# Hybrid layer: bidirectional state-space scan, latent attention, merge, FFN, final norm

A Trainium2 kernel in Tile, and a series of changes to it. Each change is traced through the code, then its result is given.

The kernel runs one transformer-like layer in sections: normalisation and projections, a convolution with a chunked scan in both directions, attention over eight heads, a gated merge, and an FFN that computes its block products with seven multiplications in place of eight. Each fp32 operand of `mm3` is split into a float32r high part and a low part, and `mm3` adds three matmuls into one PSUM tile. DRAM tiles such as `y2_d` carry results between sections, and `x1_d` and `bt_d` carry them within the last section. The last section takes most of its SBUF space from tag `u` with `NU` = 80 slots, and `run` walks a list of FFN and down-projection steps whose loads and splits are traced ahead of their matmuls. Semaphore waits come from the recorded accesses to each tile, so the order in which the code traces writes and reads decides what waits for what.

## The inputs

The reference program's inputs, by name, type and shape:

~~~text
x: float32 [1, 1024, 1024]
c: float32 [1, 1024]
ctx: float32 [1, 256, 1024]
c_ctx: float32 [1024]
w_ada: float32 [1, 1024, 6144]
b_ada: float32 [1, 6144]
w_norm_mix: float32 [1, 1024]
w_in: float32 [1, 1024, 7680]
w_q_norm: float32 [1, 256]
w_uq: float32 [1, 256, 1536]
w_kv_norm: float32 [1, 128]
w_ukv: float32 [1, 128, 2048]
conv_w: float32 [1, 5, 3072]
conv_b: float32 [1, 3072]
dt_bias: float32 [1, 2, 32]
a_log: float32 [1, 2, 32]
d_skip: float32 [1, 32]
w_ssd_norm: float32 [1, 2048]
w_o_mla: float32 [1, 1024, 1024]
w_o_ssd: float32 [1, 2048, 1024]
w_out: float32 [1, 1024, 1024]
w_norm_ffn: float32 [1, 1024]
w_ffn_in: float32 [1, 1024, 5632]
w_ffn_down: float32 [1, 2816, 1024]
w_norm_final: float32 [1024]
~~~

## The kernel

This version passes the check below. Parts that the changes do not touch are left out, as marked.

~~~python
import math
from contextlib import ExitStack
import numpy as np
import concourse.bass as bass
import concourse.tile as tile
from concourse import mybir
from concourse._compat import with_exitstack
F32 = mybir.dt.float32
F32R = mybir.dt.float32r
BF16 = mybir.dt.bfloat16
AF = mybir.ActivationFunctionType
ALU = mybir.AluOpType
AX = mybir.AxisListType
PSUM = bass.MemoryType.PSUM
DRAM = bass.MemoryType.DRAM
P = 128
D = 1024
T = 1024
TCX = 256
NT = T // P
NC = NT + TCX // P
TA = T + TCX
KD = D // P
EPS = 1e-6
GRID_W = 64
H = 8
ROPE = 64
ATTN_SCALE = (128 + 64) ** -0.5
DIN = 2048
G = 4
R = 8
HD = 64
NST = 128
FF = 2816
NFF = FF // P
THETA = 10000.0
C_WMIX, C_WFFN, C_WFIN, C_WQN, C_WKVN = 0, 8, 16, 24, 26
C_CONVW, C_CONVB, C_WSSD, C_BADA, C_C, C_DSK = 27, 147, 171, 187, 235, 251
C_N = 267
K_ID, K_ONE, K_SEL2, K_UP, K_LO, K_CK, K_SK, K_CS = 0, 128, 256, 258, 386, 514, 770, 1026
K_N = 1026 + 2048
R_X, R_B = 0, 512
RA_N = 640
R_BT, R_CT, R_XD, R_SZ = 0, 128, 256, 768
RB_N = 1280
NU, NW, NE = 80, 20, 4
ZG_A, ZG_B, ZG_C, ZG_D, ZG_E = 0, 2, 5, 6, 0
@with_exitstack
def hybrid_layer(ctx, tc, ins, out):
    nc = tc.nc
    V, S, GP, PE, SY = nc.vector, nc.scalar, nc.gpsimd, nc.tensor, nc.sync
    def pool(name, bufs=1, space=None, side=None, es=ctx):
        kw = {"reuse_waits": "tile"}
        if space is not None:
            kw["space"] = space
        if space == DRAM:
            kw = {"space": DRAM}
        if side is not None:
            kw["side"] = side
        return es.enter_context(tc.tile_pool(name=name, bufs=bufs, **kw))
# ... lines 61 to 64 left out
    xT_d = dr.tile([KD, P, T], F32, name="xT_d")
    mq_d = [dr.tile([4, P, TA], F32, name=f"mq_d{s}") for s in "hl"]
    csT_d = dr.tile([NT, 64, P], F32, name="csT_d")
    ra_d = [dr.tile([NC, P, RA_N], F32, name=f"ra_d{g}") for g in range(G)]
    rb_d = [dr.tile([NT, P, RB_N], F32, name=f"rb_d{g}") for g in range(G)]
    sb_d = [[dr.tile([P, 512], F32, name=f"sb_d{g}_{c}") for c in range(NT)] for g in range(G)]
    sf_d = [dr.tile([P, 512], F32, name=f"sf_d{g}") for g in range(G)]
    gT_d = [dr.tile([P, T], F32, name=f"gT_d{k}") for k in range(16)]
    oT_d = [dr.tile([P, T], F32, name=f"oT_d{k}") for k in range(H)]
    x1_d = [dr.tile([P, T], F32, name=f"x1_d{k}") for k in range(KD)]
    bt_d = [[dr.tile([P, 512], F32, name=f"bt_d{i}_{j}") for j in range(NFF // 2)] for i in range(7)]
    y2_d = [dr.tile([4, P, T], F32, name=f"y2_d{k}") for k in range(G)]
    kc = cp.tile([P, K_UP], F32, name="kc")
    cols = cp.tile([P, C_N], F32, name="cols")
# ... lines 79 to 83 left out
    epsc = cp.tile([P, 1], F32, name="epsc")
    V.memset(epsc, EPS)
    modt = cp.tile([P, 6, KD, 2], F32, name="modt")
    a1 = cp.tile([P, KD, 2], F32, name="a1")
    a2 = cp.tile([P, KD], F32, name="a2")
    def wload(src, scale=None):
        n = src.shape[-1]
        raw = wp.tile([P, n], F32, tag="wr", name="wraw", bufs=2)
        hi = wp.tile([P, n], F32R, tag="wh", name="whi", bufs=4)
        lo = wp.tile([P, n], F32R, tag="wl", name="wlo", bufs=4)
# ... lines 94 to 112 left out
    def wnext(ahead=2):
        i = wpos[0]
        wpos[0] += 1
        while len(wtiles) < min(i + 1 + ahead, len(wseq)):
            n, j, sc = wseq[len(wtiles)]
            wtiles.append(wload(ins[n][j], sc))
        return wtiles[i]
    def mm3(ps, sh, sl, mh, ml, first, last, more=False):
        PE.matmul(ps, lhsT=sh, rhs=mh, start=first, stop=False, skip_group_check=more)
        PE.matmul(ps, lhsT=sh, rhs=ml, start=False, stop=False, skip_group_check=more)
        PE.matmul(ps, lhsT=sl, rhs=mh, start=False, stop=last, skip_group_check=more)
    def bc3(ap, n):
        return ap.unsqueeze(2).to_broadcast([ap.shape[0], ap.shape[1], n])
    def hs(hf):
        return slice(hf * 512, hf * 512 + 512)
    def ada_cols(j, hf, pa, pc):
        S.activation(rows, pa, AF.Copy)
        for q in range(4):
            PE.matmul(pc[:, 2 * q : 2 * q + 2], lhsT=rows[:, q * P : q * P + P], rhs=sel2, start=True, stop=True)
        o = C_BADA + 8 * j + 4 * hf
        V.tensor_tensor(modt[:, j, 4 * hf : 4 * hf + 4], pc[:, 0:8].rearrange("p (b v) -> p b v", v=2),
                        bc3(cols[:, o : o + 4], 2), ALU.add)
# ... lines 135 to 146 left out
    def steps(it, n):
        for _ in range(n):
            if next(it, 0) == 0:
                return
    esH = ExitStack()
    hp = pool("hT", side="right", es=esH)
    hT = [[hp.tile([P, T], F32R, name=f"hT{s}{k}") for k in range(KD)] for s in "hl"]
    esHc = ExitStack()
    hcp = pool("hcT", side="right", es=esHc)
    hcT = [[hcp.tile([P, TCX], F32R, name=f"hcT{s}{k}") for k in range(KD)] for s in "hl"]
    esD = ExitStack()
    dp = pool("dtp", es=esD)
    dt_t = dp.tile([P, NC, 64], F32, name="dt_t")
    cs_t = dp.tile([P, NC, 64], F32, name="cs_t")
    wst_t = dp.tile([P, NC, 64], F32, name="wst_t")
    dec_t = dp.tile([P, NC, 64], F32, name="dec_t")
    lc = dp.tile([P, KD, 32], F32, name="lc")
    rows = dp.tile([P, 512], F32, name="rows")
    msk = dp.tile([P, 2 * P], F32, name="msk")
# ... lines 166 to 171 left out
    cs_ = ap_.tile([P, 16], F32, name="cs_")
# ... lines 173 to 177 left out
    def wada(src):
        na[0] += 1
        w = wp.tile([P, 1024], F32, tag=("wh", "wl")[na[0] % 2], name="wada", bufs=4)
        SY.dma_start(w, src)
        return w
    def ada_in(j, ps, wtile):
        return ada_steps(j, wtile, [ps.tile([P, 512], F32, tag="pa", name="pa", bufs=2) for _ in range(2)],
                         ps.tile([P, 512], F32, tag="pc", name="pc", bufs=1))
    def xraw(t):
        xr = ap_.tile([P, D], F32, tag="xr", name="xr", bufs=6)
        SY.dma_start(xr, ins["ctx"][(t - NT) * P : (t - NT + 1) * P] if t >= NT else ins["x"][t * P : t * P + P])
        return xr
    def xkeep(xr, xs):
        for q in range(2):
            pt = psA.tile([P, 512], F32, tag="ptx", name="ptx", bufs=2)
            for b in range(4):
                k = q * 4 + b
                PE.transpose(pt[:, b * P : b * P + P], xr[:, k * P : k * P + P], ident)
            S.activation(xs[:, q * 4 : q * 4 + 4], pt.rearrange("p (b l) -> p b l", l=P), AF.Copy)
    def xstore(t, xs):
        SY.dma_start(xT_d[:, :, t * P : t * P + P].rearrange("k p l -> p k l"), xs)
    def xscale(xr):
        st = ap_.tile([P, 2], F32, tag="st", name="st", bufs=12)
        sq = ap_.tile([P, D], BF16, tag="xsq", name="xsq", bufs=1)
        S.activation(sq, xr, AF.Square, accum_out=st[:, 0:1])
        S.activation(st[:, 1:2], st[:, 0:1], AF.Sqrt, scale=1.0 / D, bias=epsc)
        V.reciprocal(st[:, 1:2], st[:, 1:2])
        V.tensor_scalar(xr, xr, st[:, 1:2], None, ALU.mult)
    def modulated(hf, xn):
        n = len(xn) * P
        v = 0 if hf < 2 else 1
        for k in range(KD):
            pt = psA.tile([P, 512], F32, tag="pt", name="pt", bufs=3)
            for i, x_ in enumerate(xn):
                PE.transpose(pt[:, i * P : i * P + P], x_[:, k * P : k * P + P], ident)
            hf32 = ap_.tile([P, 512], F32, tag="hf32", name="hf32", bufs=2)
# ... lines 214 to 228 left out
    for t in range(4):
        xs_t.append(xp.tile([P, KD, P], F32, name=f"xs{t}"))
# ... lines 231 to 241 left out
    ck = bp.tile([P, NT, 32], F32, name="ck")
    sk = bp.tile([P, NT, 32], F32, name="sk")
    dtb = bp.tile([P, 64], F32, name="dtb")
    nega = bp.tile([P, 64], F32, name="nega")
    dr_ = bp.tile([P, NC, 64], F32, name="dr_")
    w1 = bp.tile([P, NC, 64], F32, name="w1")
    def misc_tile(t):
        c0 = 0 if t < NT else 256
        n = 512 - c0
        pm = psB.tile([P, 512], F32, tag="pm", name="pm", bufs=2)
# ... lines 252 to 259 left out
        mt = bp.tile([P, 512], F32, tag="mt", name="mt", bufs=3)
        st = bp.tile([P, 2], F32, tag="stb", name="stb", bufs=3)
        junk = bp.tile([P, 256], F32, tag="junkb", name="junkb", bufs=1)
# ... lines 263 to 274 left out
        if t < NT:
            r4 = bp.tile([P, 4, 32], F32, tag="r4", name="r4", bufs=2)
# ... lines 277 to 288 left out
    def misc_out(t, mt):
        b0 = 0 if t < NT else 2
        pt = psB.tile([P, 4, P], F32, tag="pt", name="ptb", bufs=1)
        for b in range(b0, 4):
            PE.transpose(pt[:, b, :], mt[:, b * P : b * P + P], ident)
        of = bp.tile([P, 4, P], F32, tag="of", name="of", bufs=2)
        oh = bp.tile([P, 4, P], F32R, tag="oh", name="oh", bufs=2)
        ol = bp.tile([P, 4, P], F32R, tag="ol", name="ol", bufs=2)
# ... lines 297 to 319 left out
    def xprep(t):
        if t < NT:
            xs = ap_.tile([P, KD, P], F32, tag="xs", name="xs", bufs=1)
            xkeep(xn_t[t], xs)
            xstore(t, xs)
        xscale(xn_t[t])
    pend = [None]
    def misc(t):
        mt = misc_tile(t)
        if pend[0] is not None:
            misc_out(*pend[0])
        pend[0] = (t, mt)
# ... lines 332 to 350 left out
    UW = T + 4 + TCX + 4
    def proj_block(w, pps):
        wh, wl = w
        for k in range(KD):
            c = slice(k * P, k * P + P)
            for hf in range(2):
                mm3(pps[hf], wh[:, c], wl[:, c], hT[0][k][:, hs(hf)], hT[1][k][:, hs(hf)], k == 0, k == KD - 1)
    def xbc_mm(b):
        w = wnext()
        pps = [ps1.tile([P, 512], F32, tag="pp", name="pp", bufs=5) for _ in range(2)]
        proj_block(w, pps)
        if b < 20:
            ppc = ps1.tile([P, 512], F32, tag="pp", name="ppc", bufs=5)
            for k in range(KD):
                c = slice(k * P, k * P + P)
                mm3(ppc[:, 0:TCX], w[0][:, c], w[1][:, c], hcT[0][k], hcT[1][k], k == 0, k == KD - 1)
            pps.append(ppc)
        return pps
# ... lines 369 to 383 left out
    pcf = psB.tile([P, NC, 32], F32, tag="pm", name="pcf", bufs=2)
    pcb = psB.tile([P, NC, 32], F32, tag="pm", name="pcb", bufs=2)
# ... lines 386 to 389 left out
    for q in range(2):
        ptt = psB.tile([P, 5, 64], F32, tag="pm", name="ptt", bufs=2)
# ... lines 392 to 397 left out
    for q in range(2):
        pct = psB.tile([64, 4, P], F32, tag="pt", name="pct", bufs=1)
        for i in range(4):
            PE.transpose(pct[:, i, :], cs_t[:, q * 4 + i, :], ident)
        cst = bp.tile([64, 4, P], F32, tag="cst", name="cst", bufs=1)
# ... lines 403 to 405 left out
    esB.close()
    def h8(t_, dirn, g, t):
        o = dirn * 32 + g * R
        return t_[:, t, o : o + R]
    def v8(ap):
        return ap.rearrange("p (h q) -> p h q", q=HD)
    def weighted(g, t, dirn, xap):
        xw = sc.tile([P, 512], F32, tag="xw", name="xw", bufs=2)
        GP.tensor_tensor(v8(xw), v8(xap), bc3(h8(wst_t, dirn, g, t), HD), ALU.mult)
        return xw
    def chunk_state(g, t, dirn, s_prev, pst):
        sn = (s1p if dirn else sc).tile([P, 512], F32, tag=f"s{dirn}", name="sn", bufs=2)
        if s_prev is None:
            V.tensor_copy(sn, pst)
        else:
            GP.tensor_tensor(v8(sn), v8(s_prev), bc3(h8(dec_t, dirn, g, t), HD), ALU.mult)
            V.tensor_tensor(sn, sn, pst, ALU.add)
        return sn
    def split_lo(tag, src, lo=None):
        hi = s1p.tile([P, src.shape[-1]], F32R, tag=tag, name=tag, bufs=2)
        if lo is None:
            lo = src.bitcast(F32R)
        S.activation(hi, src, AF.Copy)
        V.tensor_tensor(lo, src, hi, ALU.subtract)
        return hi, lo
    def reverse_scan(g, new_ps):
# ... lines 432 to 434 left out
        def fetch(i):
            t, dirn = seq[i]
            if t not in cache or i > 3:
                xb = s1p.tile([P, RA_N], F32, tag="xb", name="xb", bufs=2)
                SY.dma_start(xb, ra_d[g][t])
                cache[t] = xb[:, R_X : R_X + 512], split_lo("bh", xb[:, R_B : R_B + P])
            xap, b_ = cache[t]
            xl = s1p.tile([P, 512], F32R, tag="xl", name="xl", bufs=2)
            return b_ + split_lo("xh", weighted(g, t, dirn, xap), xl)
# ... lines 444 to 455 left out
    with ExitStack() as es:
        p1 = pool("pc1", es=es)
        ps1b = pool("psC1b", space=PSUM, es=es)
        def ps_pt():
            return ps1b.tile([P, 512], F32, tag="pt", name="ptc", bufs=3)
        def xbc_conv(b, pps):
            nn = UW - 4 if b < 20 else T
            u = p1.tile([P, UW], F32, tag="u", name="u", bufs=2)
# ... lines 464 to 470 left out
            sv = p1.tile([P, UW - 4], F32, tag="sv", name="sv", bufs=2)
            def cw(j):
                o = C_CONVW + b * 5 + j
                return cols[:, o : o + 1]
# ... lines 475 to 479 left out
        def xbc_out(b, sv):
            sv3 = sv[:, 0:T].rearrange("p (c l) -> p c l", l=P)
            def trans(f_off, g):
                xt = p1.tile([P, NC, P], F32, tag="xt", name="xt", bufs=1)
# ... lines 484 to 493 left out
            def rb_store(off, src):
                SY.dma_start(rb_d[g][:, :, off : off + P].rearrange("c p f -> p c f"), src)
            if b < 16:
                g, bb = b // 4, b % 4
                trans(R_X + bb * P, g)
                xd = p1.tile([P, NT, P], F32, tag="xd", name="xd", bufs=1)
# ... lines 500 to 509 left out
        def ada_load():
            j, hf = halves[0]
            ws = []
            for k in range(KD):
                w = p1.tile([P, 512], F32, tag="wa2", name="wa2", bufs=8)
                S.dma_start(w, ins["w_ada"][j * KD + k][:, hs(hf)])
                ws.append(w)
            return ws
        def ada_half(ws):
            j, hf = halves.pop(0)
            pa = ps1.tile([P, 512], F32, tag="pp", name="pa", bufs=5)
            for k in range(KD):
                i = k % 4
                PE.matmul(pa[32 * i : 32 * i + 32, :], lhsT=lc[:, k, :], rhs=ws[k], start=k < 4, stop=k >= 4,
                          tile_position=(0, 32 * i))
            ada_cols(j, hf, pa, ps_pt())
# ... lines 526 to 570 left out
        for i in range(4):
            steps(scan, 3)
            steps(zg_steps(lambda: ps1.tile([P, 512], F32, tag="pp", name="pp", bufs=5),
                           lambda: p1.tile([P, T], F32, tag="xd", name="zt1", bufs=1)), 100)
# ... lines 575 to 577 left out
    with ExitStack() as es:
        p2 = pool("pc2", es=es)
        ps2 = pool("psC2", space=PSUM, es=es)
        def zg_all():
            for _ in range(28):
                yield from zg_steps(lambda: ps2.tile([P, 512], F32, tag="pp", name="pp2", bufs=3),
                                    lambda: p2.tile([P, T], F32, tag="zt", name="zt", bufs=1))
        zg = zg_all()
        def ld(tag, src, shape, bufs=2):
            t_ = p2.tile(shape, F32, tag=tag, name=tag, bufs=bufs)
            SY.dma_start(t_, src)
            return t_
        def load_in(i):
            g, t = i // NT, i % NT
            return dict(
                bc=ld("bc", rb_d[g][t][:, 0:R_XD], [P, R_XD], 4),
                cf=ld("cf", csT_d[t, g * R : g * R + R, :].partition_broadcast(P), [P, R, P]),
                cb=ld("cb", csT_d[t, 32 + g * R : 32 + g * R + R, :].partition_broadcast(P), [P, R, P]))
        def load_out(i, c):
            g, t = i // NT, i % NT
            c["sb"] = ld("sbt", sb_d[g][t], [P, 512])
            c["ra"] = ld("ra", ra_d[g][t], [P, RA_N])
            c["xz"] = ld("xz", rb_d[g][t][:, R_XD:RB_N], [P, RB_N - R_XD])
        def in_a(i, c):
# ... lines 602 to 604 left out
            c["xm"] = [p2.tile([P, 4, P], F32, tag="xm", name="xm", bufs=6) for _ in range(2)]
            for hh in range(2):
                h4 = slice(4 * hh, 4 * hh + 4)
                GP.tensor_tensor(c["xm"][hh], cf[:, h4, :], bc3(csf[:, h4], P), ALU.subtract)
            bT, cT = bc[:, R_BT : R_BT + P], bc[:, R_CT : R_CT + P]
            pg = ps2.tile([P, P], F32, tag="pg", name="pg", bufs=1)
            PE.matmul(pg, lhsT=bT, rhs=cT, start=True, stop=True)
            gw = p2.tile([P, 2, P], F32, tag="gw", name="gw", bufs=3)
# ... lines 613 to 615 left out
            for hh in range(2):
                xm = c["xm"][hh]
                for a in range(4):
                    h = 4 * hh + a
                    V.scalar_tensor_tensor(xm[:, a, :], cb[:, h, :], csb[:, h : h + 1], xm[:, a, :],
                                           ALU.subtract, ALU.min)
                S.activation(xm, xm, AF.Exp)
            ef = p2.tile([P, 2, 2, 2, P], F32, tag="ef", name="ef", bufs=3)
# ... lines 624 to 629 left out
        def in_b(i, c):
# ... lines 631 to 633 left out
            for hh in range(2):
                um = p2.tile([P, 4, P], F32, tag="um", name="um", bufs=3)
                GP.tensor_tensor(um, gw[:, 1:2, :].to_broadcast([P, 4, P]), bc3(dtb_[:, 4 * hh : 4 * hh + 4], P), ALU.mult)
                ums.append(um)
            for um, xm, hh in zip(ums, c["xm"], range(2)):
                for a in range(4):
# ... lines 640 to 642 left out
        def out_a(i, c, sf):
# ... lines 644 to 647 left out
            for hh in range(2):
                py = ps2.tile([P, 2, 2, P], F32, tag="py", name="py", bufs=2)
# ... lines 650 to 654 left out
            if t < NT - 1:
                pst = ps2.tile([P, 512], F32, tag="pst", name="pst", bufs=1)
# ... lines 657 to 662 left out
            pyd = ps2.tile([P, 4, P], F32, tag="pyd", name="pyd", bufs=1)
# ... lines 664 to 672 left out
        def out_b(i, c):
            yt = p2.tile([P, 2, 2, P], F32, tag="yt", name="yt", bufs=2)
            V.tensor_tensor(yt, c["ef"][:, :, 0], c["pyd"].rearrange("p (a j) l -> p a j l", j=2), ALU.add)
            GP.tensor_tensor(yt, yt, c["xz"][:, R_SZ - R_XD : RB_N - R_XD].rearrange("p (a j l) -> p a j l", j=2, l=P), ALU.mult)
            return yt.rearrange("p a j l -> p (a j) l")
        def chunk_end(i, yt):
            g, t = i // NT, i % NT
            SY.dma_start(y2_d[g][:, :, t * P : t * P + P].rearrange("j p l -> p j l"), yt)
        n = G * NT
        cs = {i: load_in(i) for i in range(2)}
# ... lines 683 to 690 left out
        for i in range(n):
            if i % NT == 0:
                sf = sc.tile([P, 512], F32, tag="s0", name="sf", bufs=2)
                SY.dma_start(sf, sf_d[i // NT])
            c = cs.pop(i)
            steps(zg, ZG_A)
# ... lines 697 to 708 left out
        steps(zg, 1000)
    esD.close()
    esH.close()
    with ExitStack() as es:
        pf = pool("pd0", es=es)
        p3 = pool("pd1", es=es)
        pv_ = pool("pd2", es=es)
        pe_ = pool("pd3", es=es)
        psD = pool("psD", space=PSUM, es=es)
        def load2(pl, j, n, name):
            r_ = []
            for s_ in range(2):
                t_ = pl[s_].tile([P, n], F32R, name=name + "hl"[s_])
                SY.dma_start(t_.bitcast(F32), mq_d[s_][j][:, 0:n])
                r_.append(t_)
            return r_
        ckv = load2((pf, pe_), 2, TA, "ckv")
        cq = [load2((pe_, pe_), b, T, f"cq{b}") for b in range(2)]
        cs4 = pe_.tile([P, T], F32, name="cs4")
        sn2 = pe_.tile([P, T], F32, name="sn2")
        SY.dma_start(cs4, ins["consts"][:, K_CS : K_CS + T])
        SY.dma_start(sn2, ins["consts"][:, K_CS + T : K_CS + 2 * T])
        krh, krl = load2((p3, p3), 3, TA, "kr")
        wk = wnext()
        wv = wnext(1)
        kk, qq, vv, uq, qrs = {}, {}, {}, {}, {}
        def head_q(h, hf):
            pair = h % 2 == 0
            if pair and hf == 0:
                uq[h // 2] = wnext(0)
            uh, ul = uq[h // 2]
            qh, ql = [p3.tile([P, 512], F32R, tag=n_, name=n_, bufs=2) for n_ in ("qh", "ql")]
            pq = psD.tile([P, T], F32, tag="sA", name="pq", bufs=2)
            for a in range(1 + pair):
                for k in range(2):
                    o = k * 384 + (a * 256 if a else (h % 2) * P)
                    c = slice(o, o + P)
                    mm3(pq[:, hs(a)], uh[:, c], ul[:, c], cq[k][0][:, hs(hf)], cq[k][1][:, hs(hf)], k == 0, k == 1)
            S.activation(qh, pq[:, 0:512], AF.Copy)
            V.tensor_tensor(ql, pq[:, 0:512], qh, ALU.subtract)
            if pair:
                pr_ = pq[:, 512:1024]
                rt = p3.tile([P, 512], F32, tag="rt", name="rt", bufs=1)
                rs = wp.tile([P, 512], F32, tag="wr", name="rs", bufs=2)
                V.tensor_tensor(rs, pr_, cs4[:, hs(hf)], ALU.mult)
                V.tensor_tensor(rt[0:64], pr_[64:128], sn2[64:128, hs(hf)], ALU.mult)
                V.tensor_tensor(rt[64:128], pr_[0:64], sn2[0:64, hs(hf)], ALU.mult)
                V.tensor_tensor(rs, rs, rt, ALU.add)
                qr = p3.tile([P, 2, 512], F32R, tag="qr", name="qr", bufs=2)
                for a in range(2):
                    S.activation(qr[:, a], rs, AF.Copy)
                    for i in (32 * a, 64 + 32 * a):
                        j = i + 32 - 64 * a
                        GP.tensor_tensor(qr[j : j + 32, a], rs[i : i + 32], qr[i : i + 32, a], ALU.subtract)
                qrs[hf] = qr
            qq[h, hf] = (qh, ql, qrs[hf][:, h % 2])
        def head_k(h):
            kh = p3.tile([P, TA], F32R, tag="kh", name="kh", bufs=2)
            kl = p3.tile([P, TA], F32R, tag="kl", name="kl", bufs=2)
            pk = psD.tile([P, T], F32, tag="sA", name="pk", bufs=2)
            pkc = psD.tile([P, TCX], F32, tag="sB", name="pkc", bufs=1)
            c = slice(h * P, h * P + P)
            for hf in range(2):
                mm3(pk[:, hs(hf)], wk[0][:, c], wk[1][:, c], ckv[0][:, hs(hf)], ckv[1][:, hs(hf)], True, True)
            mm3(pkc, wk[0][:, c], wk[1][:, c], ckv[0][:, T:TA], ckv[1][:, T:TA], True, True)
            S.activation(kh[:, 0:T], pk, AF.Copy)
            V.tensor_tensor(kl[:, 0:T], pk, kh[:, 0:T], ALU.subtract)
            S.activation(kh[:, T:TA], pkc, AF.Copy)
            V.tensor_tensor(kl[:, T:TA], pkc, kh[:, T:TA], ALU.subtract)
            kk[h] = (kh, kl)
        def pair_v(hh):
            vh = pv_.tile([P, NC, 256], F32R, tag="vh", name="vh", bufs=1)
            vl = pv_.tile([P, NC, 256], F32R, tag="vl", name="vl", bufs=1)
            c = slice(hh * 256, hh * 256 + 256)
            for q in range(3):
                tl = range(4 * q, min(4 * q + 4, NC))
                n = len(tl)
                pv = psD.tile([P, 4, 256], F32, tag="sA", name="pv", bufs=2)
# ... lines 787 to 790 left out
                S.activation(vh[:, sl], pv[:, 0:n], AF.Copy)
                V.tensor_tensor(vl[:, sl], pv[:, 0:n], vh[:, sl], ALU.subtract)
            vv[hh] = (vh, vl)
        def scores(h, qt, res):
# ... lines 795 to 797 left out
            sA = psD.tile([P, T], F32, tag="sA", name="sA", bufs=2)
            sB = psD.tile([P, TCX], F32, tag="sB", name="sB", bufs=1)
            mx = p3.tile([P, 8], F32, tag="mx", name="mx", bufs=4)
            for dst, ks in ((sB, slice(1024, 1280)), (sA[:, 0:512], slice(0, 512)), (sA[:, 512:1024], slice(512, 1024))):
# ... lines 802 to 806 left out
                if dst is sB:
                    pr = p3.tile([P, TA], F32, tag="pr", name="prob", bufs=3)
# ... lines 809 to 817 left out
            GP.tensor_tensor(pr, pr, mx[:, 6:7].to_broadcast([P, TA]), ALU.mult)
            res.append(pr)
        def transp(pr, pth, ptl, i):
            for q in range(3):
                tl = range(4 * q, min(4 * q + 4, NC))
                n = len(tl)
                pt = psD.tile([P, 4, P], F32, tag="tp", name="ptp", bufs=2)
                for a, t in enumerate(tl):
                    PE.transpose(pt[:, a, :], pr[:, t * P : t * P + P], ident)
                dh, dl = pth[:, 4 * q : 4 * q + n, i * P : i * P + P], ptl[:, 4 * q : 4 * q + n, i * P : i * P + P]
                S.activation(dh, pt[:, 0:n, :], AF.Copy)
                V.tensor_tensor(dl, pt[:, 0:n, :], dh, ALU.subtract)
                yield
        def pvmul(h, qp, v, pth, ptl):
            vh, vl = v
            c = slice((h % 2) * P, (h % 2) * P + P)
            po = psD.tile([P, 256], F32, tag="po", name="po", bufs=1)
            for t in range(NC):
                mm3(po, vh[:, t, c], vl[:, t, c], pth[:, t, :], ptl[:, t, :], t == 0, t == NC - 1)
                if t % 2 == 1 and t < NC - 1:
                    yield
            ob = p3.tile([P, 256], F32, tag="ob", name="ob", bufs=2)
            S.activation(ob, po, AF.Copy)
            S.dma_start(oT_d[h][:, qp * 256 : qp * 256 + 256], ob)
# ... lines 842 to 850 left out
        for i in range(n):
            h, qp = i // 4, i % 4
            h1, q1 = (i + 1) // 4, (i + 1) % 4
            pth = pv_.tile([P, NC, 256], F32R, tag="pth", name="pth", bufs=2)
            ptl = pv_.tile([P, NC, 256], F32R, tag="ptl", name="ptl", bufs=2)
# ... lines 856 to 867 left out
            if h + 1 < H:
# ... lines 869 to 872 left out
                if qp == 2:
                    head_q(h + 1, 1)
                if qp == 3 and h % 2 == 1:
                    steps(pv, 9)
                    pair_v((h + 1) // 2)
        steps(pv, 9)
    with ExitStack() as es:
        p4 = pool("pe", es=es)
        psE = pool("psE", space=PSUM, es=es)
        def u(name, dt=F32):
            return p4.tile([P, 512], dt, tag="u", name=name, bufs=NU)
        def ps():
            return psE.tile([P, 512], F32, tag="ps", name="pse", bufs=8)
        def split(src, new=u):
            hi, lo = new("hi", F32R), new("lo", F32R)
            S.activation(hi, src, AF.Copy)
            V.tensor_tensor(lo, src, hi, ALU.subtract)
            return hi, lo
        def fetch(src, hf):
            lr = u("lo", F32R)
            SY.dma_start(lr.bitcast(F32), src[:, hs(hf)])
            return lr
        def load_half(src, hf, sums=None, fast=False, lr=None):
            lr = lr if lr is not None else fetch(src, hf)
            hi, lo = u("hi", F32R), lr.bitcast(F32)
            if sums is not None:
                sq_add(sums, hf, lo)
            if fast:
                V.tensor_copy(hi, lo)
            else:
                S.activation(hi, lo, AF.Copy)
            V.tensor_tensor(lr, lo, hi, ALU.subtract)
            return hi, lr
        def y2_src(k):
            return y2_d[k // 4][k % 4]
        def load_y2(k, hf, lr=None):
            return load_half(y2_src(k), hf, ssy, k < 8 and k % 2 == 0, lr)
        def sq_add(sums, hf, src, eng=None):
            if sums[hf] is None:
                sums[hf] = u("sqa")
                S.activation(sums[hf], src, AF.Square)
            else:
                sq = u("sq")
                S.activation(sq, src, AF.Square)
                (eng or GP).tensor_tensor(sums[hf], sums[hf], sq, ALU.add)
        def half(w, srcs, hf):
            pp = ps()
            n = len(srcs)
            for k in range(n):
                c = slice(k * P, k * P + P)
                mm3(pp, w[0][:, c], w[1][:, c], *srcs[k][hf], k == 0, k == n - 1)
            return pp
        def rstd_cols(src, n):
            pc = ps()
            for t in range(4):
                PE.matmul(pc[:, t : t + 1], lhsT=src[:, t * P : t * P + P], rhs=ones[:, 0:1], start=True, stop=True)
            rf = p4.tile([P, 4], F32, tag="rf", name="rf", bufs=4)
            S.activation(rf, pc[:, 0:4], AF.Sqrt, scale=1.0 / n, bias=epsc)
            V.reciprocal(rf, rf)
            return rf
        def to_rows(rf):
            pb = ps()
            for t in range(4):
                PE.matmul(pb[:, t * P : t * P + P], lhsT=rf[:, t : t + 1].to_broadcast([P, P]), rhs=ident,
                          start=True, stop=True)
            r_ = u("rst")
            S.activation(r_, pb, AF.Copy)
            return r_
        def ld(name, src, new=u):
            t_ = new(name)
            SY.dma_start(t_, src)
            return t_
        def gate(k):
            return [ld("gt", gT_d[k][:, hs(hf)]) for hf in range(2)]
        ssy = [None, None]
        acc = [[None, None] for _ in range(KD)]
        raw = [fetch(y2_src(k), hf) for hf in range(2) for k in range(8)]
        y2 = [[load_y2(k, 0, raw[k])] for k in range(8)]
        for k in range(8):
            y2[k].append(load_y2(k, 1, raw[8 + k]))
        y2b = []
        for d in range(KD):
            w = wnext()
            for hf in range(2):
                acc[d][hf] = u("acc")
                S.activation(acc[d][hf], half(w, y2, hf), AF.Copy)
                if d >= 4:
                    continue
                y2b.append([load_y2(8 + 2 * d + hf, 0)])
        for k in range(8):
            y2b[k].append(load_y2(8 + k, 1))
        oT = []
        gts = []
        def gated(d, hf, rss):
            gt = gts[d][hf]
            GP.tensor_tensor(gt, gt, rss, ALU.mult)
            GP.tensor_tensor(acc[d][hf], acc[d][hf], gt, ALU.mult)
        for d in range(KD):
            w = wnext()
            gts.append(gate(8 + d))
            for hf in range(2):
                V.tensor_tensor(acc[d][hf], acc[d][hf], half(w, y2b, hf), ALU.add)
            if d == 1:
                rcs = [rstd_cols(ssy[hf], DIN) for hf in range(2)]
            if d == 2:
                rss = [to_rows(rc) for rc in rcs]
                for d_ in range(2):
                    for hf in range(2):
                        gated(d_, hf, rss[hf])
            if d >= 2:
                for hf in range(2):
                    gated(d, hf, rss[hf])
            oT.append([load_half(oT_d[d], 0)])
        for d in range(KD):
            oT[d].append(load_half(oT_d[d], 1))
        mg = []
        for d in range(KD):
            w = wnext()
            gt = gate(d)
            mg.append([])
            for hf in range(2):
                V.tensor_tensor(gt[hf], gt[hf], half(w, oT, hf), ALU.mult)
                V.tensor_tensor(gt[hf], gt[hf], acc[d][hf], ALU.add)
                mg[d].append(split(gt[hf]))
        sqa = [None, None]
        bx = [{} for _ in range(4)]
        bop = {}
        def out_block(hf, d):
            w = wnext()
            xr = ld("x1", xT_d[d][:, hs(hf)])
            V.scalar_tensor_tensor(xr, half(w, mg, hf), modt[:, 2, d, 0:1], xr, ALU.mult, ALU.add)
            sq_add(sqa, hf, xr, V if hf and d > 3 else GP)
            S.dma_start(x1_d[d][:, hs(hf)], xr)
            return xr
        def h2_block(hf, d, x_, r_):
            h_ = u("h2")
            V.scalar_tensor_tensor(h_, x_, a2[:, d : d + 1], r_, ALU.mult, ALU.mult)
            S.activation(h_, h_, AF.Identity, bias=modt[:, 3, d, 0:1])
            bx[d % 4][(11 if d < 4 else 21) + hf] = h_
        pws = []
        def uw(name, dt=F32):
            return pws[0].tile([P, 512], dt, tag="uw", name=name, bufs=NW)
        def a_prep(i, q, get):
            if i == 7:
                V.tensor_tensor(q[21], q[11], q[21], ALU.subtract)
            elif i == 6:
                V.tensor_tensor(q[21], get(22), q[21], ALU.subtract)
            r_ = split(get({1: 11, 2: 12, 7: 21, 6: 21, 4: 22, 5: 11, 3: 12}[i]), uw)
            if i == 6:
                V.tensor_tensor(q[11], q[21], q[11], ALU.add)
                V.tensor_tensor(q[12], q[12], q[21], ALU.subtract)
            return r_
        A_NEW = {1: 11, 2: 12, 7: 21, 6: 22}
        A_ORDER = (1, 7, 6, 2, 5, 4, 3)
        at = [0, 0]
        def fill(steps_, w, n_):
            while at[w] < min(n_, len(steps_)):
                steps_[at[w]][w]()
                at[w] += 1
        def run(steps_, ahead, loads, pieces):
            for n_, (_, _, mm, post) in enumerate(steps_):
                fill(steps_, 0, n_ + 1 + loads)
                fill(steps_, 1, n_ + 1 + ahead)
                mm()
                post()
                if pieces:
                    pieces.pop(0)()
                for st_ in [x for x in late if x[0] <= n_]:
                    st_[1]()
                    late.remove(st_)
                now[0] = n_
        late, now = [], [0]
        acts = {}
        def act_sums(j):
            a11, a12 = acts.pop(j)
            a21, a22 = acts.pop(j + NFF // 2)
            t2, t1, t4 = u("t2"), u("t1"), u("t4")
            GP.tensor_tensor(a12, a22, a12, ALU.subtract)
            GP.tensor_tensor(t2, a12, a11, ALU.add)
            GP.tensor_tensor(t1, a22, t2, ALU.subtract)
            GP.tensor_tensor(t4, a21, t2, ALU.subtract)
            def store(fs):
                for i, t_ in fs:
                    SY.dma_start(bt_d[i - 1][j], t_)
            late.append((now[0] + 2, lambda: store(((1, a11), (2, a21)))))
            late.append((now[0] + 6, lambda: store(((7, a12), (6, t2), (4, t4), (5, t1), (3, a22)))))
        def ffn_pair(f):
            q, st, held = {}, {}, {}
            def get(k):
                if k not in q:
                    b_, o = (f if k < 20 else NFF + f), (0 if k in (11, 21) else 512)
                    q[k] = ld("wr", ins["w_ffn"][b_][:, o : o + 512])
                return q[k]
            def load(i):
                if i in A_NEW:
                    get(A_NEW[i])
            def prep(i):
                for i_ in A_ORDER[: A_ORDER.index(i) + 1] if i in (7, 6, 5, 3) else (i,):
                    if i_ not in held:
                        if i_ == 7:
                            get(21)
                        if i_ == 6:
                            get(12)
                        held[i_] = a_prep(i_, q, get)
            def mm(i):
                b = st["b", i] = ps() if i not in (2, 3) else st["b", {2: 1, 3: 5}[i]]
                ah, al = held[i]
                for k in range(4):
                    c = slice(k * P, k * P + P)
                    mm3(b, ah[:, c], al[:, c], *bop[i, k], k == 0 and i not in (2, 3), k == 3, i in (2, 3))
            def post(i):
                b = st["b", i]
                if i == 1:
                    st[1] = u("p1")
                    S.activation(st[1], b, AF.Copy)
                elif i == 2:
                    st[0] = u("sg")
                    S.activation(st[0], b, AF.Silu)
                elif i == 6:
                    V.tensor_tensor(st[1], st[1], b, ALU.add)
                    st[7] = u("u3")
                    V.tensor_tensor(st[7], st[1], st["b", 7], ALU.add)
                elif i == 4:
                    c = u("c21")
                    V.tensor_tensor(c, st[7], b, ALU.add)
                    GP.tensor_tensor(st[0], c, st[0], ALU.mult)
                elif i == 5:
                    st[5] = u("c22")
                    V.tensor_tensor(st[5], st[7], b, ALU.add)
                elif i == 3:
                    c = st[1]
                    V.tensor_tensor(c, c, b, ALU.add)
                    S.activation(c, c, AF.Silu)
                    GP.tensor_tensor(c, c, st[5], ALU.mult)
                    acts[f] = (st[0], c)
                    if f >= NFF // 2:
                        act_sums(f - NFF // 2)
            return {i: [(lambda f_=f_, i=i: f_(i)) for f_ in (load, prep, mm, post)] for i in range(1, 8)}
        pairs = [ffn_pair(f) for j in range(NFF // 2) for f in (j, j + NFF // 2)]
        ffn = [p_[i] for i in (1, 2, 7, 6, 4, 5, 3) for p_ in pairs[:NE]]
        ffn += [p_[i] for p_ in pairs[NE:] for i in (1, 7, 2, 6, 5, 4, 3)]
        x1 = {}
        wfb = []
        sqf = [None, None]
        FINAL = {2: (0, 0), 4: (4, 0), 5: (4, 1), 3: (0, 1)}
        def fin_half(hf):
            rc = rstd_cols(sqf[hf], D)
            for t in range(4):
                for q in range(2):
# ... lines 1122 to 1130 left out
                    r0 = (hf * 4 + t) * P
                    SY.dma_start(out[r0 : r0 + P, q * 512 : q * 512 + 512], ot)
        def down():
            nj = NFF // 2
# ... lines 1135 to 1138 left out
            def geta(j):
                def get(k):
                    if k not in qa[j]:
                        t_ = j + (nj if k in (12, 22) else 0)
                        c = slice(512, 1024) if k > 20 else slice(0, 512)
                        qa[j][k] = ld("wr", ins["w_down"][t_][:, c])
                    return qa[j][k]
                return get
            def load(i, j):
                if i in A_NEW:
                    geta(j)(A_NEW[i])
                tb[i, j] = ld("tb", bt_d[i - 1][j])
                if i in FINAL and j < 4:
                    d, hf = FINAL[i][0] + j, FINAL[i][1]
                    x1[d, hf] = ld("x1", x1_d[d][:, hs(hf)])
                if i == 6 and j < 2:
                    wfb.append(ld("wfb", ins["w_norm_final"][j * 512 : j * 512 + 512].partition_broadcast(P)))
            def prep(i, j):
                held[i, j] = a_prep(i, qa[j], geta(j)) + split(tb.pop((i, j)), uw)
            def mm(i, j):
                if j == 0:
                    held[i] = [ps() for _ in range(4)]
                if i == 3 and j < nj - 4:
                    rows_ = [(p, j) for p in range(4)]
                elif i == 3 and j < nj - 1:
                    rows_ = []
                elif i == 3:
# ... lines 1166 to 1172 left out
            def done(d, hf, c):
                x_ = x1[d, hf]
                V.scalar_tensor_tensor(x_, c, modt[:, 5, d, 0:1], x_, ALU.mult, ALU.add)
                sq_add(sqf, hf, x_, V)
            def post(i, j):
                if i == 5 and j == 3:
                    fin_half(0)
                if j < nj - 1:
# ... lines 1181 to 1207 left out
                if i == 3:
                    fin_half(1)
            return [[(lambda f_=f_, i=i, j=j: f_(i, j)) for f_ in (load, prep, mm, post)]
                    for i in (1, 2, 7, 6, 4, 5, 3) for j in range(nj)]
        allsteps = ffn + down()
        xs_ = [out_block(0, d) for d in range(KD)]
        xt_ = []
        for d in range(KD):
            xt_.append(out_block(1, d))
            if d == 0:
                rc = rstd_cols(sqa[0], D)
            if d == 1:
                r1 = to_rows(rc)
            if d >= 2:
                h2_block(0, d - 2, xs_[d - 2], r1)
                bop[1 + (d - 2) // 4, (d - 2) % 4] = split(bx[(d - 2) % 4][11 if d < 6 else 21])
            if d >= 4:
                fill(allsteps, 0, d - 3)
        esW.close()
        pws.append(pool("pw", side="right", es=es))
        fill(allsteps, 1, 2)
        for d in (6, 7):
            h2_block(0, d, xs_[d], r1)
            bop[2, d % 4] = split(bx[d % 4][21])
        r2 = []
        def second(j):
            for d in (j, j + 4):
                h2_block(1, d, xt_[d], r2[1])
            q = bx[j]
            V.tensor_tensor(q[12], q[22], q[12], ALU.subtract)
            bop[7, j] = split(q[12])
        def t2_(j):
            q = bx[j]
            V.tensor_tensor(q[12], q[12], q[11], ALU.add)
            bop[6, j] = split(q[12])
        def t4_(j):
            q = bx[j]
            V.tensor_tensor(q[21], q[21], q[12], ALU.subtract)
            bop[4, j] = split(q[21])
        def t1_(j):
            q = bx[j]
            V.tensor_tensor(q[11], q[22], q[12], ALU.subtract)
            bop[5, j] = split(q[11])
        def b22_(j):
            bop[3, j] = split(bx[j][22])
# ... lines 1253 to 1277 left out
    def blk(w):
        kk, n = w.shape
        return w.reshape(kk // P, P, n // P, P).transpose(2, 1, 0, 3).reshape(n // P, P, kk)
    def col(v):
        return v.reshape(-1, P).T
    def tiles4(w):
        return w.reshape(-1, P, w.shape[1])
# ... lines 1285 to 1312 left out
def kernel(**inputs):
# ... lines 1314 to 1318 left out
    for name, a in arrays.items():
        ins[name] = nc.dram_tensor(name, a.shape, mybir.dt.from_np(a.dtype), kind="ExternalInput").ap()
    out = nc.dram_tensor("out", (T, D), F32, kind="ExternalOutput").ap()
# ... lines 1322 to 1326 left out
~~~

## The check

Each version is built for the chip and then run in the instruction-level simulator with its race detector on. The run must end, and the outputs must be finite and agree with the reference within bounds. A version can fail by a data race (a PSUM bank conflict among them), a semaphore race, a deadlock, NaN or inf, wrong values, a read of memory that it has not written, or a refusal by the build. The simulator fills memory that was never written with NaN and refuses most reads of bytes that still belong to an earlier tile. Tile gives a tile its slot at its first write; tiles of one tag take their slots in the order in which the code first writes them, while other ready work may be reordered; a deadlock over slots is found when the kernel is built.

## Change 1, to the kernel above

~~~diff
--- before.py
+++ after.py
@@ -903,10 +903,8 @@
                 S.activation(hi, lo, AF.Copy)
             V.tensor_tensor(lr, lo, hi, ALU.subtract)
             return hi, lr
-        def y2_src(k):
-            return y2_d[k // 4][k % 4]
-        def load_y2(k, hf, lr=None):
-            return load_half(y2_src(k), hf, ssy, k < 8 and k % 2 == 0, lr)
+        def load_y2(k, hf):
+            return load_half(y2_d[k // 4][k % 4], hf, ssy, k < 8 and k % 2 == 0)
         def sq_add(sums, hf, src, eng=None):
             if sums[hf] is None:
                 sums[hf] = u("sqa")
@@ -946,10 +944,9 @@
             return [ld("gt", gT_d[k][:, hs(hf)]) for hf in range(2)]
         ssy = [None, None]
         acc = [[None, None] for _ in range(KD)]
-        raw = [fetch(y2_src(k), hf) for hf in range(2) for k in range(8)]
-        y2 = [[load_y2(k, 0, raw[k])] for k in range(8)]
+        y2 = [[load_y2(k, 0)] for k in range(8)]
         for k in range(8):
-            y2[k].append(load_y2(k, 1, raw[8 + k]))
+            y2[k].append(load_y2(k, 1))
         y2b = []
         for d in range(KD):
             w = wnext()
~~~

The change removes `raw` and `y2_src`, so each of the first sixteen `y2_d` halves is fetched inside its own `load_half` call and not in a list beforehand. Two things are to be checked: whether every `lo` tile holds its fetched half before the copy and subtraction read it, and whether tag `u`, in its new order of first writes, always finds a free slot among its `NU`.

With `lr` left at `None`, `load_half` runs `fetch`, whose `SY.dma_start(lr.bitcast(F32), src[:, hs(hf)])` is the first write of that `lo` tile. The Square in `sq_add`, the copy into `hi` and the in-place `V.tensor_tensor(lr, lo, hi, ALU.subtract)` follow in the trace on the same tile. The readers therefore wait for the DMA's completion, and the subtraction also waits for the Square and the copy. `y2_d[k // 4][k % 4]` is the block `y2_src(k)` named, and the remaining callers pass only `k` and `hf`.

Sixteen calls make 48 first writes: 16 `lo`, 16 `hi`, 2 `sqa` and 14 `sq`. That is below 80 even with nothing released. The `d` loop adds 16 `acc` and 16 tiles of `y2b`, so 66 stay live besides short `sq` tiles, each released after its add.

The last eight `load_y2(8 + k, 1)` need 16 more, 82 in all. The 32 tiles of `y2` are last read by the matmuls at `d` = 7, which need weights, PSUM and `acc` tiles traced earlier. Their release waits on no later load.

Verdict: it passes the check.

Result: the version passed the check.

## Change 2, to the kernel above

~~~diff
--- before.py
+++ after.py
@@ -1002,7 +1002,7 @@
             xr = ld("x1", xT_d[d][:, hs(hf)])
             V.scalar_tensor_tensor(xr, half(w, mg, hf), modt[:, 2, d, 0:1], xr, ALU.mult, ALU.add)
             sq_add(sqa, hf, xr, V if hf and d > 3 else GP)
-            S.dma_start(x1_d[d][:, hs(hf)], xr)
+            SY.dma_start(x1_d[d][:, hs(hf)], xr)
             return xr
         def h2_block(hf, d, x_, r_):
             h_ = u("h2")
~~~

The change issues the stores of `xr` into `x1_d` in `out_block` from the sync queue and not from the scalar queue. Two things are to be checked: whether each later `ld("x1", ...)` from `x1_d` is ordered after the store of the same half, and whether no store on the sync queue waits for work that needs a load queued behind it.

`out_block` makes 16 stores into `x1_d`, all traced in the two loops over `d`. During these loops `fill(allsteps, 0, d - 3)` reaches only 4 steps, all FFN. The FFN has 28 + 126 = 154 steps, and the first load from `x1_d` belongs to `i` = 2, after eleven more steps of `i` = 1, at index 165. Each such load is traced after the store of its half, so it waits on that store's completion. The wait is what orders them: the Trainium skill, "DMA: Bandwidth & Descriptors", says that sharing a queue does not.

The store waits for `V.scalar_tensor_tensor`, which needs `xr`, loaded just before it, `mg` and `modt`, written earlier in the trace, and `w`, which `wnext` loaded in this call or earlier. Loads queued behind it bring the next `xr`, later weights and `wr` tiles, none of which feeds this `xr`.

`h2_block` writes a fresh `h_`, so nothing overwrites `xr` under the store. Counting 32 `mg`, 16 `xr`, 6 `h2`, 12 splits, 4 `wr`, 2 sums and `r1` gives 73 of 80 slots, besides short `sq` tiles, each released after its add.

Verdict: it passes the check.

Result: the version passed the check.

## Change 3, to the kernel above

~~~diff
--- before.py
+++ after.py
@@ -712,8 +712,8 @@
     with ExitStack() as es:
         pf = pool("pd0", es=es)
         p3 = pool("pd1", es=es)
-        pv_ = pool("pd2", es=es)
-        pe_ = pool("pd3", es=es)
+        pe_ = pool("pd2", es=es)
+        pv_ = pool("pd3", es=es)
         psD = pool("psD", space=PSUM, es=es)
         def load2(pl, j, n, name):
             r_ = []
~~~

The change opens the pool `pe_` before the pool `pv_`, which exchanges the places of their tiles in SBUF. Two things are to be checked: whether every tile of `pe_` and `pv_` waits at its new address for the last access to the earlier tiles there, and whether the early loads of `ckv`, `cq`, `cs4` and `sn2` wait on nothing that depends on them.

The printed tiles of `pe_` are the low part of `ckv` at 5,120 bytes per partition, four `cq` tiles, `cs4` and `sn2` at 4,096 each: 29,696 bytes. Those of `pv_` are `vh`, `vl` and two buffers each of `pth` and `ptl`, six times 10,240: 61,440 bytes. Exchanging the pools moves each by the size of the other and leaves the sum at 91,136. `pool` passes `"reuse_waits": "tile"`, so a tile's first write waits for the accesses to whichever tiles held its bytes before. The `ExitStack` closes pools in reverse of opening, so the stack order stays consistent.

The earlier tenants belong to code above `esD.close()` and `esH.close()`, traced in full before any load here, down to `steps(zg, 1000)`. None of that code can read `ckv`, `cq`, `cs4` or `sn2`, which do not exist yet. Each wait therefore points backward in the trace.

Inside the section every `pe_` tile has its own name and is loaded once, so no later tile rotates into its slot. The pools stay disjoint, and `pv_` takes no bytes from a live `pe_` tile.

Verdict: it passes the check.

Result: the version passed the check.

## Change 4, to the kernel above

~~~diff
--- before.py
+++ after.py
@@ -1111,6 +1111,27 @@
         pairs = [ffn_pair(f) for j in range(NFF // 2) for f in (j, j + NFF // 2)]
         ffn = [p_[i] for i in (1, 2, 7, 6, 4, 5, 3) for p_ in pairs[:NE]]
         ffn += [p_[i] for p_ in pairs[NE:] for i in (1, 7, 2, 6, 5, 4, 3)]
+        def h2_rest():
+            r_ = to_rows(rstd_cols(sqa[1], D))
+            for d in range(KD):
+                h2_block(1, d, xt_[d], r_)
+                j = d % 4
+                if d > 3:
+                    q = bx[j]
+                    V.tensor_tensor(q[12], q[22], q[12], ALU.subtract)
+                    bop[7, j] = split(q[12])
+            for j in range(4):
+                q = bx[j]
+                V.tensor_tensor(q[12], q[12], q[11], ALU.add)
+                bop[6, j] = split(q[12])
+            for i, k in ((4, 21), (5, 11), (3, 22)):
+                for j in range(4):
+                    q = bx[j]
+                    if i != 3:
+                        V.tensor_tensor(q[k], q[21] if i == 4 else q[22], q[12], ALU.subtract)
+                    bop[i, j] = split(q[k])
+        first = ffn[0][2]
+        ffn[0][2] = lambda: (h2_rest(), first())
         x1 = {}
         wfb = []
         sqf = [None, None]
~~~

The change adds `h2_rest`, which computes the second half's `h2` blocks and remaining `bop` operands just before the first FFN matmul. Two things are to be checked: whether every `bop` entry a matmul reads comes from `bx` blocks holding the values its formula expects, wherever `second`, `t2_`, `t4_`, `t1_` and `b22_` also run, and whether tag `u` has slots for all tiles then live.

`bx[j][21]` is set by `h2_block(0, j + 4)`, once for each `j`, before any FFN matmul. The calls `h2_block(1, ...)` in `h2_rest` and in `second` renew only keys 12 and 22. Two places then change key 21 in place: `h2_rest`, by `V.tensor_tensor(q[k], q[21] ..., q[12], ALU.subtract)` for `i` = 4, and `t4_`, by `V.tensor_tensor(q[21], q[21], q[12], ALU.subtract)`.

The diff leaves `t4_` in place, the only printed writer of `bop[4, j]` in the version it starts from, where `mm(4)` first reads that entry at step 16. `h2_rest` runs inside step 0. Both have therefore run by step 16. Whichever is second starts from a `q[21]` already reduced, so its `bop[4, j]` has had `q[12]` taken away twice. Key 11 is likewise overwritten by `h2_rest` and by `t1_`, so a `t2_` that runs after `h2_rest` also adds the wrong block into `q[12]`.

For tag `u`, the 40 split tiles of the superseded set have no matmul reader and are released after their own subtraction, so they hold no slot for later work.

The doubled subtraction enters `c = u("c21")`, is multiplied into `st[0]`, the first token half, and reaches that half's rows of `out`.

Verdict: it gives wrong values.

Result: the version gave wrong values.

~~~text
output 0 (1, 1024, 1024): relative error 1.318e+00 (under 2e-2 is asked for); farthest at (0, 233, 256): 1260.73193359375 for -1576.5709228515625
~~~
